# A change to a kernel

A Trainium2 kernel in Tile for eight cores. Each change is traced through the code before it is run; then its result is given, and at the end why.

## The inputs

From the reference program:

~~~python
D_MODEL = 1024
BATCH = 1
SEQ = 512
DEPTH = 1
HEAD_DIM = 64
N_HEADS = D_MODEL // HEAD_DIM
N_HEADS_A = N_HEADS // 2
N_HEADS_B = N_HEADS - N_HEADS_A
DILATED_CONFIGS = ((128, 1), (512, 4), (2048, 16))
BLOCK = 128
KV_RANK = D_MODEL // 8
IDX_HEADS = 8
IDX_DIM = 64
IDX_SCALE = (IDX_HEADS * IDX_DIM) ** -0.5
TOPK_MAX = 256
D_FF = -(-8 * D_MODEL // (3 * 256)) * 256
EPS = 1e-6
SPLITS = (N_HEADS_A * HEAD_DIM, N_HEADS_A * HEAD_DIM, N_HEADS_A * HEAD_DIM,
          N_HEADS_B * HEAD_DIM, KV_RANK,
          IDX_HEADS * IDX_DIM, IDX_DIM, IDX_HEADS)
D_IN = sum(SPLITS)
D_MIX = 2 * D_MODEL
D_CONV = D_MIX // 2
D_LRU = D_MIX - D_CONV
CONV_GROUPS = 8
LRU_HEADS = 8
LRU_HEAD_DIM = D_LRU // LRU_HEADS
CONV_KERNEL = 31
SHORT_CONV = 4
LRU_C = 8.0
D_IN_2 = 3 * D_CONV + 2 * D_LRU
_drawn_inputs = setup_float32
def setup_float32(seed=0):
    out = dict(first_inputs(seed))
    for name, value in second_inputs(seed + 1).items():
        if name != "x":
            out[name + "_2"] = value
    return out
def setup_float32(seed=0):
    import zlib
    import numpy as np
    out = dict(_drawn_inputs(seed))
    spreads = {}
    factors = {'b_ada': 3.321,
     'g_attn': 3.475,
     'kv_norm_g': 8.0,
     'g_ffn': 8.0,
     'dw_b_2': 6.475,
     'cln_g_2': 3.789,
     'cln_b_2': 8.0,
     'pw2_b_2': 7.011,
     'br_2': 46.048,
     'bi_2': 8.0}
    for name, (base, spread) in spreads.items():
        noise = np.random.default_rng([zlib.crc32(name.encode()), seed]).standard_normal(out[name].shape)
        drawn = base * np.exp(spread * noise) if base else spread * noise
        out[name] = __import__('jax').numpy.asarray(drawn.astype(out[name].dtype))
    for name, factor in factors.items():
        out[name] = (out[name] * factor).astype(out[name].dtype)
    return out
def setup_inputs():
    return {k: jnp.asarray(v).astype(jnp.bfloat16) for k, v in setup_float32(0).items()}
~~~

## The kernel

This version passes the check below. Parts that the changes do not touch are left out, as marked.

~~~python
import math
import numpy as np
import ml_dtypes
import concourse.bass as bass
from concourse import mybir
BF = mybir.dt.bfloat16
F32 = mybir.dt.float32
F32R = mybir.dt.float32r
AF = mybir.ActivationFunctionType
OP = mybir.AluOpType
AX = mybir.AxisListType
ALL = ("core_a", "core_b", "hbm")
NEG = -1.0e30
NBF = ml_dtypes.bfloat16
def input_shard_spec():
    return {
        "x": (None, ALL, None),
        "c": (None, ALL),
        "w_ada": (None, ALL, None),
        "c_2": (None, ALL),
        "mod_w_2": (None, ALL, None),
        "dw_w_2": (None, None, ALL),
# ... lines 23 to 31 left out
def _bf(a):
    return np.asarray(a, np.float32).astype(NBF)
def _consts():
# ... lines 35 to 60 left out
    for t in range(4):
        for hp in range(2):
            lb[np.arange(64), t, hp * 64 + np.arange(64)] = 1.0
            lb[64:66, t, hp * 64:(hp + 1) * 64] = sb[2 * t + hp]
    c["lb"] = _bf(lb.reshape(66, 512))
    q = np.arange(512)[:, None]
# ... lines 67 to 74 left out
    c["idrep"] = _bf(r)
    c["nident"] = _bf(-np.eye(128))
    return c
def kernel(tc, ins, outs):
# ... lines 79 to 82 left out
    pid_sp = nc.sync.partition_id()
    pid_gp = nc.gpsimd.partition_id()
    def exchange(*xs):
        with tc.collective(replica_groups=groups, shared_outs=[x[0] for x in xs], sems=len(xs)) as cc:
            ns = [cc.remote_dma_broadcast_einops(d, s, remote_sem=r, **p) for (d, s, p), r in zip(xs, cc.sems)]
            for (d, _, _), r, n in zip(xs, cc.sems, ns):
                cc.wait_inc(r, n, acquire=[d])
    AG = {"repeat": "R p f -> S p R f"}
    A2A = {"rearrange": "R p S f -> S p R f"}
    E_ = mybir.EngineType
    with tc.manual_schedule(engines={E_.PE, E_.Activation, E_.DVE, E_.SP}), \
            tc.sbuf_pool(name="sb", bufs=1) as sb, tc.psum_pool(name="ps", bufs=1) as ps:
        def T(name, shape, dt=BF, tag=None):
            return sb.tile(shape, dt, name=name, tag=tag or name)
        def bank(name="mm", dt=F32):
            return ps.tile([128, 512], dt, name=name, tag="mm", bufs=2)
        def bank4(name, dt=F32):
            return ps.tile([128, 512], dt, name=name, tag="pb", bufs=4)
        def bank1(name):
            return ps.tile([128, 512], F32, name=name, tag="acc", bufs=2)
        act = nc.scalar.activation
        tt = nc.vector.tensor_tensor
        ts = nc.vector.tensor_scalar
        stt = nc.vector.scalar_tensor_tensor
        mm = nc.tensor.matmul
        gts = nc.gpsimd.tensor_scalar
        gtt = nc.gpsimd.tensor_tensor
        gdma = nc.gpsimd.dma_start
        hist = []
        tiny = []
        sync = mybir.DependencyInfo(mybir.DependencyClass.Sync, mybir.DependencyReason.DATA)
        def ld(out, in_, win=4, after=None):
            i = nc.sync.dma_start(out=out, in_=in_)
            if len(hist) >= win:
                tc.add_manual_dep(i.ins, hist[-win].name, sync, reason="bounds the load queue ahead of the exchanges")
            if after is not None:
                tc.add_manual_dep(i.ins, after.ins.name, sync, reason="keeps the queue clear for an exchange")
            hist.append(i.ins)
            for _ in range(0 if len(hist) <= 26 else 1 if len(hist) < 36 else 2):
                if tiny:
                    o_, i_ = tiny.pop(0)
                    nc.sync.dma_start(out=o_, in_=i_)
        dmy = T("dmy", [128, 512])
        def warm(n, p=None):
            b_ = p if p is not None else bank("warm")
            for _ in range(n):
                mm(b_[:], lhsT=dmy[:, 0:128], rhs=dmy[:], start=True, stop=True)
        def fl(a):
            return a.rearrange("p a b -> p (a b)")
        def v3(a):
            return a.rearrange("p (a b) -> p a b", a=8)
        def bc(v, n=8):
            return v.unsqueeze(2).to_broadcast([128, n, 64])
        def bt(v, n=8):
            return v.unsqueeze(1).to_broadcast([128, n, 64])
        w_ada = T("w_ada", [128, 6144], tag="w_ada")
        nc.scalar.dma_start(out=w_ada[:, 0:1024], in_=ins["w_ada"][0, :, 0:1024])
        nc.scalar.preload_act_table_set("natural_log_exp_and_others")
        cT = T("cT", [128, 2])
        ld(cT[:, 0:1], ins["c"].rearrange("o p -> p o"))
        tiny.append((cT[:, 1:2], ins["c_2"].rearrange("o p -> p o")))
        xo = T("xo", [64, 1024], tag="xo")
        ld(xo[:], ins["x"][0])
        ld(w_ada[:, 1024:2048], ins["w_ada"][0, :, 1024:2048])
        identf = T("identf", [64, 64], F32)
        ld(identf[:], cst["identf"][:, :])
        ident = T("ident", [128, 128])
        gdma(out=ident[:], in_=cst["ident"][:, :])
        prow = {}
        def params(tile, names, row=0, q=None):
            for n in names:
                src = ins[n]
                src = src[0] if len(src.shape) == 2 else src[:]
                cnt = src.shape[0] // 128
                d = (tile[row:row + cnt, :], src.rearrange("(r p) -> r p", p=128))
                if q is None:
                    gdma(out=d[0], in_=d[1])
                else:
                    q.append(d)
                prow[n] = row
                row += cnt
        prm = T("prm", [57, 128])
        params(prm, ("b_ada", "g_attn", "kv_norm_g"))
        w_in = ins["w_in"][0].rearrange("(k p) c -> p k c", p=128)
        wx = T("wx", [128, 8, 584], tag="wx")
        wk2 = T("wk2", [128, 8, 2, 64], tag="wk2")
        for i in range(2):
            ld(wk2[:, :, i, :], w_in[:, :, 2688:2752], 6)
        for k in range(2):
            ld(wx[:, k], w_in[:, k, 2176:2760], 6)
        qa = T("qa", [70, 512], tag="qa")
        ka = T("ka", [70, 512], tag="ka")
        mb = T("mb", [66, 512], tag="mb")
        nident = T("nident", [128, 128])
        tiny.append((nident[:], cst["nident"][:, :]))
        tiny.append((ka[64:70, :], cst["kaug"][:, :]))
        tiny.append((mb[64:66, :], cst["kaug"][0:2, :]))
        prmb = T("prmb", [80, 128])
        params(prmb, ("g_ffn", "g_final", "norm_g_2", "mod_b_2", "final_g_2", "cln_g_2", "cln_b_2", "pw2_b_2"), 0, tiny)
        prmc = T("prmc", [8, 128])
        row = 0
        for n, cnt in (("sc_w_2", 4), ("sc_b_2", 1), ("br_2", 1), ("bi_2", 1), ("lam_2", 1)):
            tiny.append((prmc[row:row + cnt, :], ins[n][0] if cnt > 1 else ins[n][:, :]))
            prow[n] = row
            row += cnt
        dwb = T("dwb", [1, 128])
        tiny.append((dwb[:], ins["dw_b_2"][:, :]))
        dw4 = T("dw4", [32, 4, 32])
        nc.vector.memset(dw4[:], 0.0)
        for m_ in range(8):
            ns = 4 if m_ < 7 else 3
            tiny.append((dw4[4 * m_:4 * m_ + 4, 0:ns, :],
                         ins["dw_w_2"][0, 4 * m_:4 * m_ + ns, :].rearrange("s (g c) -> g s c", g=4)))
        idrep = T("idrep", [128, 32])
        tiny.append((idrep[:], cst["idrep"][:, :]))
        zz = T("zz", [128, 8192], tag="zz")
        wqc = zz[:, 0:5120].rearrange("p (k c) -> p k c", k=8)
        modw2 = zz[:, 5120:8192]
        qiT = T("qiT", [128, 4, 2, 64], F32, tag="qiT")
        nc.gpsimd.memset(qiT[:], 0.0)
        qb = T("qb", [128, 2, 4, 2, 64], tag="qb")
        nc.gpsimd.memset(qb[:], 0.0)
        nc.vector.memset(dmy[:], 0.5)
        ones = T("ones", [128, 128])
        nc.vector.memset(ones[:], 1.0)
        onef = T("onef", [128, 128], F32)
        nc.gpsimd.memset(onef[:], 1.0)
        eps = T("eps", [128, 1], F32)
        nc.vector.memset(eps[:], 1e-6)
        eps2 = T("eps2", [128, 1], F32)
        nc.vector.memset(eps2[:], 1e-12)
        lnh = T("lnh", [128, 1], F32)
        nc.vector.memset(lnh[:], math.log(0.5))
        ca = T("ca", [128, 2, 2])
        cth = T("cth", [128, 2], F32)
        def silu_c(i):
            e = cth[:, i:i + 1]
            ts(out=e, in0=cT[:, i:i + 1], scalar1=-1.0, scalar2=80.0, op0=OP.mult, op1=OP.min)
            act(e, e, AF.Exp)
            ts(out=e, in0=e, scalar1=1.0, scalar2=None, op0=OP.add)
            nc.vector.reciprocal(e, e)
            tt(out=e, in0=e, in1=cT[:, i:i + 1], op=OP.mult)
            nc.vector.tensor_copy(ca[:, i, 0:1], e)
            tt(out=ca[:, i, 1:2], in0=e, in1=ca[:, i, 0:1], op=OP.subtract)
        def rsqrt(dst, src, scale, bias):
            act(dst, src, AF.Ln, scale=scale, bias=bias)
            act(dst, dst, AF.Exp, scale=-0.5)
        silu_c(0)
        pm1 = bank("pm1")
        for j in range(16):
            mm(pm1[:, 2 * j:2 * j + 2], lhsT=w_ada[:, j * 128:(j + 1) * 128], rhs=ca[:, 0, :], start=True, stop=True)
        ssq = T("ssq", [64, 1], F32)
        xn = T("xn", [64, 1024], F32, tag="A4a")
        act(xn[:], xo[:], AF.Square, accum_out=ssq[:])
        rsqrt(ssq[:], ssq[:], 1.0 / 1024, eps[0:64])
        m1s = T("m1s", [128, 16], F32)
        i_ = nc.vector.tensor_reduce(out=m1s[:], in_=pm1[:, 0:32].rearrange("p (j i) -> p j i", i=2), axis=AX.X, op=OP.add)
        for k in range(2, 8):
            ld(wx[:, k], w_in[:, k, 2176:2760], 6, after=i_)
        cau = T("cau", [128, 256], F32)
        for hf_ in range(2):
            ld(cau[hf_ * 64:(hf_ + 1) * 64, :], cst["causal"][bass.ds(pid_sp * 64, 64), hf_ * 256:(hf_ + 1) * 256])
        dupi = T("dupi", [128, 64], F32)
        ld(dupi[:], cst["dupi"][:, :])
        for k in range(3):
            ld(wqc[:, k], w_in[:, k, 1536:2176], 6)
        ts(out=xn[:], in0=xo[:], scalar1=ssq[:], scalar2=None, op0=OP.mult)
        m1g = T("m1g", [128, 8, 16], F32)
        exchange((m1g[:], m1s[:], AG))
        pt = bank4("pt", dt=BF)
        nc.tensor.transpose(pt[:, 0:57], prm[:], ident[0:57, 0:57])
        pT = T("pT", [128, 57], F32)
        nc.scalar.copy(pT[:], pt[:, 0:57])
        tp = bank4("tp")
        for k in range(8):
            nc.tensor.transpose(tp[:, k * 64:(k + 1) * 64], xn[:, k * 128:(k + 1) * 128], identf[:])
        warm(5)
        def pc(n, c0=0, cn=1):
            r = prow[n] + c0
            return pT[:, r:r + cn]
        m1 = T("m1", [128, 16], F32)
        nc.vector.tensor_reduce(out=m1[:], in_=m1g[:].rearrange("p r f -> p f r"), axis=AX.X, op=OP.add)
        tt(out=m1[:], in0=m1[:], in1=pc("b_ada", 0, 16), op=OP.add)
        a1 = T("a1", [128, 8], F32)
        stt(out=a1[:], in0=m1[:, 8:16], scalar=1.0, in1=pc("g_attn", 0, 8), op0=OP.add, op1=OP.mult)
        hf = T("hf", [128, 8, 64], F32, tag="hf")
        hh = T("hh", [128, 2, 8, 64], tag="hh")
        hd = T("hd", [128, 2, 8, 2, 64], tag="A4c")
        for g in range(2):
            s_ = slice(4 * g, 4 * g + 4)
            tt(out=hf[:, s_], in0=v3(tp[:])[:, s_], in1=bc(a1[:, s_], 4), op=OP.mult)
            tt(out=hf[:, s_], in0=hf[:, s_], in1=bc(m1[:, s_], 4), op=OP.add)
            nc.scalar.copy(hh[:, 0, s_], hf[:, s_])
        for g in range(2):
            s_ = slice(4 * g, 4 * g + 4)
            tt(out=hh[:, 1, s_], in0=hf[:, s_], in1=hh[:, 0, s_], op=OP.subtract)
        for i in range(2):
            nc.vector.tensor_copy(hd[:, :, :, i, :], hh[:])
        def own(dst, w, first=True):
            for i in range(2):
                for k in range(8):
                    mm(dst, lhsT=w(k), rhs=hh[:, i, k, :], start=(first and i == 0 and k == 0),
                       stop=(i == 1 and k == 7), skip_group_check=not first)
        pki = bank4("pki")
        own(pki[:, 0:64], lambda k: fl(wk2[:, k]))
        kio = T("kio", [128, 64], F32)
        kio_copy = nc.scalar.copy(kio[:], pki[:, 0:64])
        kiT = T("kiT", [128, 8, 64], F32, tag="kiT")
        hg = T("hg", [128, 8, 8, 64], tag="hg")
        exchange((kiT[:], kio[:], AG), (hg[:].rearrange("p r a b -> p r (a b)"), fl(hh[:, 0]), AG))
        for k in range(3, 8):
            ld(wqc[:, k], w_in[:, k, 1536:2176], 4, after=kio_copy)
        wq = T("wq", [128, 8, 2, 64])
        wv = T("wv", [128, 8, 64])
        for i in range(2):
            ld(wq[:, :, i, :], w_in[:, :, bass.ds(pid_sp * 64 + i * 512, 64)], 3)
        ld(wv[:], w_in[:, :, bass.ds(pid_sp * 64 + 1024, 64)], 3)
        ld(qa[64:70, :], cst["qaug"][bass.ds(pid_sp * 6, 6), :])
        mska = T("mska", [128, 1024], tag="mska")
        ld(mska[:], cst["mska"][:, :], 3)
        w_uk = T("w_uk", [128, 4, 128])
        ld(w_uk[:], ins["w_uk"][0].rearrange("(t h) d r -> (h d) t r", h=2))
        w_uv = T("w_uv", [128, 8, 64])
        ld(w_uv[:], ins["w_uv"][0].rearrange("h r d -> r h d"))
        lb = T("lb", [66, 512], tag="lb")
        ld(lb[:], cst["lb"][:, :])
        for q in range(4):
            ld(w_ada[:, 2048 + q * 1024:3072 + q * 1024], ins["w_ada"][0, :, 2048 + q * 1024:3072 + q * 1024])
        for q in range(3):
            ld(modw2[:, q * 1024:(q + 1) * 1024], ins["mod_w_2"][0, :, q * 1024:(q + 1) * 1024])
        wo = T("wo", [128, 8, 1024], tag="wo")
        for t in range(8):
            ld(wo[:, t], ins["w_out"][0, t * 128:(t + 1) * 128, :], 6)
        wgu_d = ins["w_gu"][0].rearrange("(k p) (s c) -> p k s c", p=128, s=2)
        wgu = T("wgu", [128, 8, 2, 352], tag="wx")
        for k in range(8):
            ld(wgu[:, k], wgu_d[:, k, :, bass.ds(pid_sp * 352, 352)], 6)
        fs = (128, 128, 96)
        wdn = T("wdn", [128, 3, 8, 1024], tag="wdn")
        def ld_wdn(lo, hi, **kw):
            for i in range(lo, hi):
                t, r = divmod(i, 8)
                o = r * 352 + t * 128
                ld(wdn[0:fs[t], t, r], ins["w_down"][0, o:o + fs[t], :], **kw)
        ld_wdn(0, 14, win=6)
        wi2_d = ins["w_in_2"][0].rearrange("(k p) (s c) -> p k s c", p=128, s=5)
# ... lines 329 to 332 left out
        assert not tiny
        pwi = bank("pwi")
        for i in range(2):
            for k in range(8):
                mm(pwi[:, 0:8], lhsT=fl(hd[:, i, k]), rhs=wx[:, k, 576:584],
                   start=(i == 0 and k == 0), stop=(i == 1 and k == 7))
        wiP = T("wiP", [128, 4], F32)
        isc = 512.0 ** -0.5
        wv2 = pwi[:, 0:8].rearrange("p (t h) -> p t h", h=2)
        for hp in range(2):
            ts(out=wiP[hp * 64:(hp + 1) * 64, :], in0=wv2[hp * 64:(hp + 1) * 64, :, hp], scalar1=isc, scalar2=None, op0=OP.mult)
        wab = T("wab", [128, 4], F32)
        wsg = T("wsg", [128, 4], F32)
        ts(out=wsg[:], in0=wiP[:], scalar1=0.0, scalar2=2.0, op0=OP.is_ge, op1=OP.mult)
        ts(out=wsg[:], in0=wsg[:], scalar1=-1.0, scalar2=None, op0=OP.add)
        tt(out=wab[:], in0=wiP[:], in1=wsg[:], op=OP.mult)
        for u in range(2):
            pqi = bank1("pqi")
            for t in (2 * u, 2 * u + 1):
                own(pqi[:, (t % 2) * 64:(t % 2) * 64 + 64], lambda k: wx[:, k, t * 128:128 + t * 128], t % 2 == 0)
            for hp in range(2):
                s_ = slice(hp * 64, hp * 64 + 64)
                (nc.vector.tensor_copy if hp else nc.scalar.copy)(
                    qiT[s_, 2 * u:2 * u + 2, hp, :], pqi[s_, 0:128].rearrange("p (t b) -> p t b", t=2))
        rl = T("rl", [128, 2, 512], F32, tag="A4b")
        acc = T("acc", [128, 512], F32, tag="acc")
        for t in range(4):
            pl = bank4("pl")
            mm(pl[:], lhsT=fl(qiT[:, t]), rhs=fl(kiT[:]), start=True, stop=True)
            if t == 0:
                ts(out=acc[:], in0=pl[:], scalar1=0.0, scalar2=wiP[:, t:t + 1], op0=OP.max, op1=OP.mult)
            else:
                act(rl[:, t % 2], pl[:], AF.Relu, scale=wab[:, t:t + 1])
                for o in ((0, 512),) if t < 3 else ((0, 256), (256, 512)):
                    o = slice(*o)
                    stt(out=acc[:, o], in0=rl[:, t % 2, o], scalar=wsg[:, t:t + 1], in1=acc[:, o], op0=OP.mult, op1=OP.add)
        psc = bank("psc")
        for half in range(2):
            mm(psc[half * 64:(half + 1) * 64, 0:256], lhsT=dupi[:], rhs=acc[:, half * 256:(half + 1) * 256], start=True, stop=True)
        sc0 = T("sc0", [128, 256], F32, tag="sc0")
        tt(out=sc0[:], in0=psc[:, 0:256], in1=cau[:], op=OP.add)
        scf = T("scf", [64, 512], F32, tag="scf")
        nc.scalar.copy(scf[:, 0:256], sc0[0:64, :])
        nc.scalar.copy(scf[:, 256:512], sc0[64:128, :])
        pck = bank("pck")
        own(pck[:, 0:64], lambda k: wqc[:, k, 512:640])
        pqb = bank1("pqb")
        for t in range(4):
            own(pqb[:, t * 64:(t + 1) * 64], lambda k: wqc[:, k, t * 128:(t + 1) * 128], t == 0)
        cks = T("cks", [128, 64], F32)
        act(cks[:], pck[:, 0:64], AF.Square)
        ckf = T("ckf", [128, 64], F32)
        act(ckf[:], pck[:, 0:64], AF.Copy, scale=pc("kv_norm_g", 0, 1))
        pcs_ = bank("pcs_")
        mm(pcs_[:, 0:64], lhsT=onef[:], rhs=cks[:], start=True, stop=True)
        ckq = T("ckq", [128, 64], F32)
        rsqrt(ckq[:], pcs_[:, 0:64], 1.0 / 128, eps[:])
        gtt(out=ckf[:], in0=ckf[:], in1=ckq[:], op=OP.mult)
        ckg = T("ckg", [128, 8, 64], F32, tag="ckg")
        exchange((ckg[:], ckf[:], AG))
        top = T("top", [128, 128], F32)
        scw = T("scw", [128, 256], F32, tag="scw")
        state = {"r": 0, "cur": sc0}
        def rounds(n):
            for _ in range(n):
                r = state["r"]
                if r >= 16:
                    return
                t8 = top[:, r * 8:(r + 1) * 8]
                nc.vector.max(out=t8, in_=state["cur"][:])
                if r < 15:
                    nc.vector.match_replace(out=scw[:], in_to_replace=t8, in_values=state["cur"][:], imm_value=-3.0e38)
                    state["cur"] = scw
                state["r"] += 1
        pqk = bank1("pqk")
        for k in range(8):
            mm(v3(pqk[:]), lhsT=fl(wq[:, k]), rhs=hg[:, :, k, :], start=(k == 0), stop=(k == 7))
        act(qa[0:64, :], pqk[0:64, :], AF.Copy, scale=0.125)
        nc.scalar.copy(ka[0:64, :], pqk[64:128, :])
        pvt = bank("pvt")
        for k in range(8):
            mm(v3(pvt[0:64, :]), lhsT=wv[:, k], rhs=hg[:, :, k, :], start=(k == 0), stop=(k == 7))
        vT = T("vT", [64, 512], tag="vT")
        nc.scalar.copy(vT[:], pvt[0:64, :])
        pas = []
        for i in range(4):
            nk = 128 * (i + 1)
            pa = bank4("pa")
            mm(pa[:, 0:nk], lhsT=ident[:], rhs=mska[:, 512 - nk:512], start=True, stop=False)
            mm(pa[:, 0:nk], lhsT=ident[:], rhs=mska[:, 1024 - nk:1024], start=False, stop=False)
            mm(pa[:, 0:nk], lhsT=qa[:, i * 128:(i + 1) * 128], rhs=ka[:, 0:nk], start=False, stop=True)
            pas.append(pa)
        ptv = bank("ptv", dt=BF)
        for i in range(4):
            nc.tensor.transpose(ptv[:, i * 64:(i + 1) * 64], vT[:, i * 128:(i + 1) * 128], ident[0:64, 0:64])
        va = T("va", [128, 4, 64])
        pes, lss = [], []
        oaT = T("oaT", [64, 512], tag="oaT")
        qh = T("qh", [128, 256])
        qlT = T("qlT", [128, 8, 64], F32R, tag="qlT")
        ckT = T("ckT", [128, 512], F32R, tag="ckT")
        ckb = T("ckb", [128, 512], tag="ckb")
        nc.gpsimd.tensor_copy(ckb[:], fl(ckg[:]))
        dgs_ = []
        def a_exp(i):
            nk = 128 * (i + 1)
            nm = sb.tile([128, 1], F32, name="nm", bufs=4)
            nc.vector.tensor_reduce(out=nm[:], in_=pas[i][:, 0:nk], axis=AX.X, op=OP.max, negate=True)
            pe = sb.tile([128, 512], BF, name="pe", tag="peb", bufs=4)
            ls = sb.tile([128, 1], F32, name="ls", bufs=4)
            act(pe[:, 0:nk], pas[i][:, 0:nk], AF.Exp, bias=nm[:], accum_out=ls[:])
            pes.append(pe)
            lss.append(ls)
        def a_dg(i):
            nc.vector.reciprocal(lss[i][:], lss[i][:])
            dg = sb.tile([128, 128], BF, name="dg", tag="dgb", bufs=4)
            gts(out=dg[:], in0=ident[:], scalar1=lss[i][:], scalar2=None, op0=OP.mult)
            dgs_.append(dg)
        ptss = []
        def a_tr(i):
            nk = 128 * (i + 1)
            ptr = bank("ptr")
            for j in range(i + 1):
                mm(ptr[:, j * 128:(j + 1) * 128], lhsT=pes[i][:, j * 128:(j + 1) * 128], rhs=dgs_[i][:], start=True, stop=True)
            pts = sb.tile([128, 512], BF, name="pts", tag="pts", bufs=2)
            nc.scalar.copy(pts[:, 0:nk], ptr[:, 0:nk])
            ptss.append(pts)
        def a_o(i):
            for j in range(i + 1):
                mm(po[0:64, i * 128:(i + 1) * 128], lhsT=va[:, j], rhs=ptss[i][:, j * 128:(j + 1) * 128],
                   start=(i == 0), stop=(j == i), skip_group_check=True)
        silu_c(1)
        rounds(5)
        a_exp(0)
        rounds(1)
        a_exp(1)
        nc.scalar.copy(fl(va[:]), ptv[:, 0:256])
        nc.scalar.copy(ckT[:], fl(ckg[:]))
        nc.scalar.copy(qh[:], pqb[:, 0:256])
        mm(pqb[:, 0:256], lhsT=nident[:], rhs=qh[:], start=False, stop=True, skip_group_check=True)
        for hp in range(2):
            s_ = slice(hp * 64, hp * 64 + 64)
            nc.gpsimd.tensor_copy(qb[s_, 0, :, hp, :], qh[s_, :].rearrange("p (t b) -> p t b", t=4))
        rounds(1)
        a_dg(0)
        a_exp(2)
        for hp in range(2):
            s_ = slice(hp * 64, hp * 64 + 64)
            nc.scalar.copy(qb[s_, 1, :, hp, :], pqb[s_, 0:256].rearrange("p (t b) -> p t b", t=4))
        rounds(1)
        a_dg(1)
        a_exp(3)
        a_tr(0)
        a_tr(1)
        po = bank1("po")
        a_o(0)
        a_o(1)
        rounds(1)
        a_dg(2)
        rounds(1)
        a_dg(3)
        a_tr(2)
        pql = bank("pql")
        for t in range(4):
            for i in range(2):
                mm(pql[:, t * 128:(t + 1) * 128], lhsT=w_uk[:, t, :], rhs=fl(qb[:, i, t]), start=(i == 0), stop=(i == 1))
        act(fl(qlT[:]), pql[:], AF.Copy, scale=0.125)
        a_tr(3)
        pm2 = bank("pm2")
        for j in range(16, 48):
            mm(pm2[:, j:j + 1], lhsT=w_ada[:, j * 128:(j + 1) * 128], rhs=ca[:, 0, 0:1], start=True, stop=True)
        for j in range(24):
            mm(pm2[:, 48 + j:49 + j], lhsT=modw2[:, j * 128:(j + 1) * 128], rhs=ca[:, 1, 0:1], start=True, stop=True)
        m2s = T("m2s", [128, 56], F32)
        nc.scalar.copy(m2s[:], pm2[:, 16:72])
        m2g = T("m2g", [128, 8, 56], F32, tag="ckg")
        exchange((m2g[:], m2s[:], AG))
        pbs = []
        for t in range(4):
            pb = bank4("pb")
            mm(pb[:], lhsT=fl(qlT[:, 2 * t:2 * t + 2, :]), rhs=ckT[:], start=True, stop=False)
            pbs.append(pb)
        a_o(2)
        a_o(3)
        rounds(16)
        brev = T("brev", [64, 128], F32)
        nc.scalar.copy(brev[:, 8:128], top[64:128, 0:120][:, ::-1])
        nc.scalar.copy(brev[:, 0:8], top[64:128, 120:128][:, ::-1])
        nc.scalar.copy(oaT[:], po[0:64, :])
        oag = T("oag", [64, 8, 64])
        exchange((oag[:], oaT[:].rearrange("d (s t) -> d s t", s=8), {"rearrange": "R d S t -> S d R t"}))
        mrg = T("mrg", [64, 128], F32)
        thr = T("thr", [64, 1], F32)
        stt(out=mrg[:], in0=top[0:64, :], scalar=-1.0e29, in1=brev[:], op0=OP.max, op1=OP.max)
        nc.vector.tensor_reduce(out=thr[:], in_=mrg[:], axis=AX.X, op=OP.min)
        ts(out=mb[0:64, :], in0=scf[:], scalar1=thr[:], scalar2=NEG, op0=OP.is_lt, op1=OP.mult)
        ckn = T("ckn", [128, 4, 128], tag="ckn")
        pct = bank("pct", dt=BF)
        for i in range(4):
            nc.tensor.transpose(pct[:, i * 128:(i + 1) * 128], ckb[:, i * 128:(i + 1) * 128], ident[:])
        nc.scalar.copy(fl(ckn[:]), pct[:])
        pxt = bank("pxt", dt=BF)
        for j in range(8):
            nc.tensor.transpose(pxt[:, j * 64:(j + 1) * 64], xo[:, j * 128:(j + 1) * 128], ident[0:64, 0:64])
        x1 = T("x1", [128, 8, 64], F32, tag="qiT")
        nc.scalar.copy(fl(x1[:]), pxt[:])
        oa2 = T("oa2", [128, 4, 64])
        oav = oag[:].rearrange("d (t i) b -> d t i b", i=2)
        nc.gpsimd.tensor_copy(oa2[0:64], oav[:, :, 0, :])
        oa2_copy = nc.gpsimd.tensor_copy(oa2[64:128], oav[:, :, 1, :])
        PT = T("PT", [128, 4, 8, 64], tag="A4b")
        for t in range(4):
            mm(pbs[t][:], lhsT=lb[:, t * 128:(t + 1) * 128], rhs=mb[:], start=False, stop=True)
        pw = [bank1("pw"), bank1("pw")]
        def pw_a(g):
            for j in range(4 * g, 4 * g + 4):
                for t in range(4):
                    mm(pw[g][:, (j % 4) * 64:(j % 4) * 64 + 64], lhsT=wo[:, t, j * 128:(j + 1) * 128], rhs=oa2[:, t, :],
                       start=(t == 0 and j % 4 == 0), stop=False, skip_group_check=True)
        pebs, lsbs, ptbs = [], [], []
        def b_max(t):
            nmb = sb.tile([128, 1], F32, name="nmb", bufs=4)
            nc.vector.tensor_reduce(out=nmb[:], in_=pbs[t][:], axis=AX.X, op=OP.max, negate=True)
            peb = sb.tile([128, 512], BF, name="peb", tag="peb", bufs=4)
            lsb = sb.tile([128, 1], F32, name="lsb", bufs=4)
            act(peb[:], pbs[t][:], AF.Exp, bias=nmb[:], accum_out=lsb[:])
            pebs.append(peb)
            lsbs.append(lsb)
        def b_tr(t):
            nc.vector.reciprocal(lsbs[t][:], lsbs[t][:])
            dgb = sb.tile([128, 128], BF, name="dgb", tag="dgb", bufs=4)
            ts(out=dgb[:], in0=ident[:], scalar1=lsbs[t][:], scalar2=None, op0=OP.mult)
            ptb = bank("ptb")
            for j in range(4):
                mm(ptb[:, j * 128:(j + 1) * 128], lhsT=pebs[t][:, j * 128:(j + 1) * 128], rhs=dgb[:], start=True, stop=True)
            ptbs.append(ptb)
        def b_ev(t):
            dst = PT[:, :, 2 * t:2 * t + 2, :]
            srcp = ptbs[t][:].rearrange("p (j a b) -> p j a b", j=4, a=2)
            (nc.vector.tensor_copy if t % 2 == 0 else nc.scalar.copy)(dst, srcp)
        b_max(0)
        b_max(1)
# ... lines 575 to 589 left out
        pT2 = T("pT2", [128, 122], F32)
        nc.scalar.copy(pT2[:, 0:89], pt2[:, 0:89])
        act(pT2[:, 90:122], pt2[:, 90:122], AF.Copy, scale=0.5)
        b_ev(3)
        pw_a(0)
        pw_a(1)
        def pd(n, c0=0, cn=1):
            r = prow[n] + c0 + (80 if n in ("sc_w_2", "sc_b_2", "br_2", "bi_2", "lam_2") else 0)
            return pT2[:, r:r + cn]
# ... lines 599 to 603 left out
        ts(out=sp[:, 0:1], in0=lam, scalar1=-1.0, scalar2=0.0, op0=OP.mult, op1=OP.max)
        stt(out=sp[:, 1:2], in0=sp[:, 0:1], scalar=-2.0, in1=lam, op0=OP.mult, op1=OP.subtract)
        ol = T("ol", [128, 8, 64], tag="ol")
        obT = T("obT", [128, 4, 64])
        pols, pobs = [], []
        for g in range(2):
            pol = bank4("pol")
            for j in range(4):
                mm(pol[:, 0:256], lhsT=ckn[:, j], rhs=fl(PT[:, j, 4 * g:4 * g + 4]), start=(j == 0), stop=(j == 3))
            pols.append(pol)
        for g in range(2):
            (nc.scalar.copy if g else nc.vector.tensor_copy)(fl(ol[:, 4 * g:4 * g + 4]), pols[g][:, 0:256])
            pob = bank("pob")
            for h in range(4):
                s_ = slice((h % 2) * 64, (h % 2) * 64 + 64)
                mm(pob[s_, (h // 2) * 64:(h // 2) * 64 + 64], lhsT=w_uv[:, 4 * g + h, :], rhs=ol[:, 4 * g + h, :],
                   start=True, stop=True)
            pobs.append(pob)
        for g in range(2):
            (nc.scalar.copy if g else nc.vector.tensor_copy)(fl(obT[:, 2 * g:2 * g + 2]), pobs[g][:, 0:128])
        m2 = T("m2", [128, 56], F32)
        m2t = T("m2t", [128, 4, 56], F32)
        def after_heads(i):
            tc.add_manual_dep(i.ins, oa2_copy.ins.name, sync, reason="lets the head exchange go first")
        after_heads(gtt(out=m2t[:], in0=m2g[:, 0:4], in1=m2g[:, 4:8], op=OP.add))
        gtt(out=m2t[:, 0:2], in0=m2t[:, 0:2], in1=m2t[:, 2:4], op=OP.add)
        gtt(out=m2[:], in0=m2t[:, 0], in1=m2t[:, 1], op=OP.add)
        gtt(out=m2[:, 0:32], in0=m2[:, 0:32], in1=pc("b_ada", 16, 32), op=OP.add)
        gtt(out=m2[:, 32:56], in0=m2[:, 32:56], in1=pd("mod_b_2", 0, 24), op=OP.add)
        ga1, sh2, sc2, ga2 = (m2[:, i * 8:(i + 1) * 8] for i in range(4))
        shift, scale, gate = (m2[:, 32 + i * 8:40 + i * 8] for i in range(3))
        gf = pd("g_final", 0, 8)
        a2 = T("a2", [128, 8], F32)
        gts(out=a2[:], in0=sc2, scalar1=1.0, scalar2=None, op0=OP.add)
        gtt(out=a2[:], in0=a2[:], in1=pd("g_ffn", 0, 8), op=OP.mult)
        a3 = T("a3", [128, 8], F32)
        gts(out=a3[:], in0=scale, scalar1=1.0, scalar2=None, op0=OP.add)
        gtt(out=a3[:], in0=a3[:], in1=pd("norm_g_2", 0, 8), op=OP.mult)
        gtt(out=a3[:], in0=a3[:], in1=gf, op=OP.mult)
        g1p = T("g1p", [128, 8], F32)
        gts(out=g1p[:], in0=gate, scalar1=1.0, scalar2=None, op0=OP.add)
        lng = T("lng", [128, 16])
        after_heads(nc.gpsimd.tensor_copy(lng[:], pT2[:, r_:r_ + 16]))
        after_heads(gts(out=hb[:, 0:1], in0=pd("br_2"), scalar1=0.5, scalar2=None, op0=OP.mult))
        after_heads(gts(out=hb[:, 1:2], in0=pd("bi_2"), scalar1=0.5, scalar2=None, op0=OP.mult))
        gfe = T("gfe", [128, 8], F32)
        after_heads(gtt(out=gfe[:], in0=gf, in1=gf, op=OP.mult))
        gts(out=gfe[:], in0=gfe[:], scalar1=1e-6, scalar2=None, op0=OP.add)
        def col(p, j):
            n = len(p)
            b_ = j * n // 8 if n != 3 else (0, 0, 0, 0, 1, 1, 2, 2)[j]
            o = j - (min(i for i in range(8) if i * n // 8 == b_) if n != 3 else (0, 4, 6)[b_])
            return p[b_][:, o * 64:o * 64 + 64]
        def firsts(p):
            return {2: (0, 4), 3: (0, 4, 6), 4: (0, 2, 4, 6)}[len(p)]
        def evac(x, p, js, scale, base):
            for j in js:
                stt(out=x[:, j], in0=col(p, j), scalar=scale[:, j:j + 1], in1=base[:, j], op0=OP.mult, op1=OP.add)
        for g in range(2):
            for j in range(4 * g, 4 * g + 4):
                for t in range(4, 8):
                    mm(col(pw, j), lhsT=wo[:, t, j * 128:(j + 1) * 128], rhs=obT[:, t - 4, :], start=False, stop=(t == 7),
                       skip_group_check=True)
            evac(x1, pw, range(4 * g, 4 * g + 4), ga1, x1)
        tmp = T("tmp", [128, 8, 64], F32, tag="wq")
        sq = T("sq", [128, 8, 64])
        def sq_sum(x, p, lhs, st=True):
            for g in range(2):
                if st:
                    act(sq[:, 4 * g:4 * g + 4], x[:, 4 * g:4 * g + 4], AF.Square)
                for j in range(4 * g, 4 * g + 4):
                    mm(p, lhsT=lhs(j), rhs=sq[:, j, :], start=(j == 0), stop=(j == 7))
        def affine(h, x, a, r, sh):
            for j in range(8):
                ts(out=tmp[:, j], in0=x[:, j], scalar1=a[:, j:j + 1], scalar2=None, op0=OP.mult)
            for g in range(2):
                s_ = slice(4 * g, 4 * g + 4)
                tt(out=tmp[:, s_], in0=tmp[:, s_], in1=bt(r[:], 4), op=OP.mult)
                tt(out=h[:, s_], in0=tmp[:, s_], in1=bc(sh[:, s_], 4), op=OP.add)
        PIECES = ((0, 2), (2, 2), (4, 4))
        def ag3(dst, h):
            exchange(*((dst[:, p0 * 512:(p0 + n) * 512].rearrange("p (r f) -> p r f", r=8), fl(h[:, p0:p0 + n]), AG)
                       for p0, n in PIECES))
        def gk(dst, k):
            p0, n = [pc_ for pc_ in PIECES if pc_[0] <= k < pc_[0] + pc_[1]][0]
            return dst[:, p0 * 512:(p0 + n) * 512].rearrange("p (r a b) -> p r a b", r=8, a=n)[:, :, k - p0, :]
        pss = bank("pss")
        sq_sum(x1, pss[:, 0:64], lambda j: ones[:])
        r2 = T("r2", [128, 64], F32)
        rsqrt(r2[:], pss[:, 0:64], 1.0 / 1024, eps[:])
        act(sp[:, 1:2], sp[:, 1:2], AF.Exp)
        act(sp[:, 1:2], sp[:, 1:2], AF.Ln, bias=1.0)
        gtt(out=sp[:, 0:1], in0=sp[:, 0:1], in1=sp[:, 1:2], op=OP.add)
        gts(out=sp[:, 2:3], in0=sp[:, 0:1], scalar1=-4.0, scalar2=None, op0=OP.mult)
        gts(out=sp[:, 3:4], in0=sp[:, 0:1], scalar1=-8.0, scalar2=None, op0=OP.mult)
        nc.scalar.preload_act_table_set("silu_and_others")
        h2 = T("h2", [128, 8, 64], tag="wv")
# ... lines 701 to 703 left out
        warm(9)
        pgu = [(bank4("pg0"), bank4("pu0")), (bank4("pg1"), bank4("pu1")), (bank("pg2"), bank("pu2"))]
        for k0, k1 in ((0, 2), (2, 4), (4, 8)):
            for t in range(3):
                f = fs[t]
                for i in range(2):
                    for k in range(k0, k1):
                        last = mm(v3(pgu[t][i][0:f, :]), lhsT=wgu[:, k, i, t * 128:t * 128 + f], rhs=gk(gat, k),
                                  start=(k == 0), stop=(k == 7))
                        if t == 0 and i == 0 and k == 0:
                            gat_here = last
        ld_wdn(14, 24, win=3, after=gat_here)
        for s in (1, 0, 3, 4, 2):
            for k in range(0, 8, 4):
                ld(w_in2[:, s, k:k + 4], wi2_d[:, k:k + 4, s, bass.ds(pid_sp * 128, 128)], 3)
        ld(wr[:], ins["wr_2"][0, 0], 3)
        ld(wig[:], ins["wi_2"][0, 0], 3)
        pw2 = T("pw2", [128, 8, 1024], tag="wo")
        wo2a = T("wo2a", [128, 8, 1024], tag="zz")
        def ld_late(lo, hi, **kw):
            for i in range(lo, hi):
                w, k = divmod(i, 8)
                if w == 0:
                    ld(pw2[:, k], ins["pw2_w_2"][0, k * 128:(k + 1) * 128, :], **kw)
                else:
                    o = (2 - w) * 1024 + k * 128
                    ld((wo2b if w == 1 else wo2a)[:, k], ins["w_out_2"][0, o:o + 128, :], **kw)
        ld_late(0, 5, win=3)
        fa = T("fa", [128, 3, 8, 64], tag="A4c")
        fr = T("fr", [128, 3, 8, 64], tag="qb")
        for t in range(3):
            f = fs[t]
            sg = sb.tile([128, 512], BF, name="sg", tag="pts", bufs=2)
            act(sg[0:f, :], pgu[t][0][0:f, :], AF.Silu)
            tt(out=fl(fa[0:f, t]), in0=sg[0:f, :], in1=pgu[t][1][0:f, :], op=OP.mult)
        exchange(*((fr[0:fs[t], t], fa[0:fs[t], t], A2A) for t in range(3)))
        nc.scalar.preload_act_table_set("natural_log_exp_and_others")
        def later(i):
            tc.add_manual_dep(i.ins, gat_here.ins.name, sync, reason="keeps GpSimd free for the exchanges before it")
        gfs = T("gfs", [128, 8, 128], tag="wk2")
        for j in range(8):
            later(gts(out=gfs[:, j], in0=ones[:], scalar1=gfe[:, j:j + 1], scalar2=None, op0=OP.mult))
        py = [bank1("py"), bank1("py")]
# ... lines 747 to 776 left out
        later(gtt(out=D4[:], in0=idrep[:].unsqueeze(1).to_broadcast([128, 32, 32]),
            in1=pT2[:, 90:122].unsqueeze(2).to_broadcast([128, 32, 32]), op=OP.mult))
# ... lines 779 to 781 left out
        V = T("V", [128, 4, 544], tag="A4a")
# ... lines 783 to 786 left out
        def proj2(s, k0, k1):
            for k in range(k0, k1):
                m = mm(v3(secs[s][:]), lhsT=w_in2[:, s, k], rhs=gk(gat2, k), start=(k == 0), stop=(k == 7))
                if s == 1 and k == 0:
                    ld_late(5, 24, win=3, after=m)
# ... lines 792 to 798 left out
        stt(out=vp[:], in0=tg[:], scalar=1.0, in1=secs[0][:], op0=OP.add, op1=OP.mult)
# ... lines 800 to 833 left out
        tt(out=om[:], in0=al[:], in1=al[:], op=OP.mult)
        tt(out=sq[:], in0=vcr[:], in1=vcr[:], op=OP.mult)
# ... lines 836 to 846 left out
        tt(out=var[:], in0=mean[:], in1=mean[:], op=OP.mult)
        stt(out=var[:], in0=psm[:, 64:128], scalar=1.0 / 1024, in1=var[:], op0=OP.mult, op1=OP.subtract)
# ... lines 849 to 869 left out
        stt(out=it[:], in0=it[:], scalar=1.0, in1=xs[:], op0=OP.add, op1=OP.mult)
        tt(out=om[:], in0=om[:], in1=it[:], op=OP.mult)
# ... lines 872 to 874 left out
        tt(out=yl[:], in0=hs[:], in1=sls[:], op=OP.mult)
# ... lines 876 to 937 left out
~~~

## The check

Each version is built for the chip and then run in the instruction-level simulator with its race detector on. The run must end, and the outputs must be finite and agree with the reference within bounds. A version can fail by a data race, a semaphore race, a deadlock, NaN or inf, wrong values, a read of memory that it has not written, or a refusal by the build. The simulator fills memory that was never written with NaN and refuses most reads of bytes that still belong to an earlier tile. Tile gives a tile its slot at its first write; tiles of one tag take their slots in the order in which the code first writes them, while other ready work may be reordered; a deadlock over slots is found when the kernel is built. The race detector takes semaphore waits and drains, with what follows from them, as order. Queue order serves between TensorE's matmuls and transposes, except in the row-tile case below; on another engine it does not order a compute instruction's write after an earlier compute instruction's read, whatever the distance. It also counts as data races, when nothing orders them, two engines on one PSUM bank and 32-partition quadrant, reads included; two matmuls from different row tiles of one tiling mode into one bank and quadrant; and two Pool instructions in which different Q7 cores both read or both write the same 16 partitions, the cores being counted from each operand's start partition. A wait on an engine's compute instruction covers its earlier compute instructions. Most reads of SBUF or PSUM bytes last written under another tensor's name are refused, padding included.

## Change 1, to the kernel above

~~~diff
--- before.py
+++ after.py
@@ -166,9 +166,7 @@
         w_in = ins["w_in"][0].rearrange("(k p) c -> p k c", p=128)
         wx = T("wx", [128, 8, 584], tag="wx")
         wk2 = T("wk2", [128, 8, 2, 64], tag="wk2")
-        for i in range(2):
-            ld(wk2[:, :, i, :], w_in[:, :, 2688:2752], 6)
-        for k in range(2):
+        for k in range(3):
             ld(wx[:, k], w_in[:, k, 2176:2760], 6)
         qa = T("qa", [70, 512], tag="qa")
         ka = T("ka", [70, 512], tag="ka")
@@ -221,9 +219,8 @@
             act(e, e, AF.Exp)
             ts(out=e, in0=e, scalar1=1.0, scalar2=None, op0=OP.add)
             nc.vector.reciprocal(e, e)
-            tt(out=e, in0=e, in1=cT[:, i:i + 1], op=OP.mult)
-            nc.vector.tensor_copy(ca[:, i, 0:1], e)
-            tt(out=ca[:, i, 1:2], in0=e, in1=ca[:, i, 0:1], op=OP.subtract)
+            tt(out=ca[:, i, 0:1], in0=e, in1=cT[:, i:i + 1], op=OP.mult)
+            stt(out=ca[:, i, 1:2], in0=e, scalar=cT[:, i:i + 1], in1=ca[:, i, 0:1], op0=OP.mult, op1=OP.subtract)
         def rsqrt(dst, src, scale, bias):
             act(dst, src, AF.Ln, scale=scale, bias=bias)
             act(dst, dst, AF.Exp, scale=-0.5)
@@ -237,8 +234,10 @@
         rsqrt(ssq[:], ssq[:], 1.0 / 1024, eps[0:64])
         m1s = T("m1s", [128, 16], F32)
         i_ = nc.vector.tensor_reduce(out=m1s[:], in_=pm1[:, 0:32].rearrange("p (j i) -> p j i", i=2), axis=AX.X, op=OP.add)
-        for k in range(2, 8):
-            ld(wx[:, k], w_in[:, k, 2176:2760], 6, after=i_)
+        for i in range(2):
+            ld(wk2[:, :, i, :], w_in[:, :, 2688:2752], 6, after=i_)
+        for k in range(3, 8):
+            ld(wx[:, k], w_in[:, k, 2176:2760], 6)
         cau = T("cau", [128, 256], F32)
         for hf_ in range(2):
             ld(cau[hf_ * 64:(hf_ + 1) * 64, :], cst["causal"][bass.ds(pid_sp * 64, 64), hf_ * 256:(hf_ + 1) * 256])
@@ -412,8 +411,17 @@
         pvt = bank("pvt")
         for k in range(8):
             mm(v3(pvt[0:64, :]), lhsT=wv[:, k], rhs=hg[:, :, k, :], start=(k == 0), stop=(k == 7))
+        qh = T("qh", [128, 256])
+        nc.scalar.copy(qh[:], pqb[:, 0:256])
+        mm(pqb[:, 0:256], lhsT=nident[:], rhs=qh[:], start=False, stop=True, skip_group_check=True)
+        for hp in range(2):
+            s_ = slice(hp * 64, hp * 64 + 64)
+            nc.gpsimd.tensor_copy(qb[s_, 0, :, hp, :], qh[s_, :].rearrange("p (t b) -> p t b", t=4))
         vT = T("vT", [64, 512], tag="vT")
         nc.scalar.copy(vT[:], pvt[0:64, :])
+        for hp in range(2):
+            s_ = slice(hp * 64, hp * 64 + 64)
+            nc.scalar.copy(qb[s_, 1, :, hp, :], pqb[s_, 0:256].rearrange("p (t b) -> p t b", t=4))
         pas = []
         for i in range(4):
             nk = 128 * (i + 1)
@@ -422,14 +430,18 @@
             mm(pa[:, 0:nk], lhsT=ident[:], rhs=mska[:, 1024 - nk:1024], start=False, stop=False)
             mm(pa[:, 0:nk], lhsT=qa[:, i * 128:(i + 1) * 128], rhs=ka[:, 0:nk], start=False, stop=True)
             pas.append(pa)
+        qlT = T("qlT", [128, 8, 64], F32R, tag="qlT")
+        pql = bank("pql")
+        for t in range(4):
+            for i in range(2):
+                mm(pql[:, t * 128:(t + 1) * 128], lhsT=w_uk[:, t, :], rhs=fl(qb[:, i, t]), start=(i == 0), stop=(i == 1))
+        act(fl(qlT[:]), pql[:], AF.Copy, scale=0.125)
         ptv = bank("ptv", dt=BF)
         for i in range(4):
             nc.tensor.transpose(ptv[:, i * 64:(i + 1) * 64], vT[:, i * 128:(i + 1) * 128], ident[0:64, 0:64])
         va = T("va", [128, 4, 64])
         pes, lss = [], []
         oaT = T("oaT", [64, 512], tag="oaT")
-        qh = T("qh", [128, 256])
-        qlT = T("qlT", [128, 8, 64], F32R, tag="qlT")
         ckT = T("ckT", [128, 512], F32R, tag="ckT")
         ckb = T("ckb", [128, 512], tag="ckb")
         nc.gpsimd.tensor_copy(ckb[:], fl(ckg[:]))
@@ -461,24 +473,20 @@
             for j in range(i + 1):
                 mm(po[0:64, i * 128:(i + 1) * 128], lhsT=va[:, j], rhs=ptss[i][:, j * 128:(j + 1) * 128],
                    start=(i == 0), stop=(j == i), skip_group_check=True)
-        silu_c(1)
+        e = cth[:, 1:2]
+        gts(out=e, in0=cT[:, 1:2], scalar1=-1.0, scalar2=80.0, op0=OP.mult, op1=OP.min)
+        act(e, e, AF.Exp)
+        gts(out=e, in0=e, scalar1=1.0, scalar2=-1.0, op0=OP.add, op1=OP.pow)
+        gtt(out=ca[:, 1, 0:1], in0=e, in1=cT[:, 1:2], op=OP.mult)
         rounds(5)
         a_exp(0)
         rounds(1)
         a_exp(1)
         nc.scalar.copy(fl(va[:]), ptv[:, 0:256])
         nc.scalar.copy(ckT[:], fl(ckg[:]))
-        nc.scalar.copy(qh[:], pqb[:, 0:256])
-        mm(pqb[:, 0:256], lhsT=nident[:], rhs=qh[:], start=False, stop=True, skip_group_check=True)
-        for hp in range(2):
-            s_ = slice(hp * 64, hp * 64 + 64)
-            nc.gpsimd.tensor_copy(qb[s_, 0, :, hp, :], qh[s_, :].rearrange("p (t b) -> p t b", t=4))
         rounds(1)
         a_dg(0)
         a_exp(2)
-        for hp in range(2):
-            s_ = slice(hp * 64, hp * 64 + 64)
-            nc.scalar.copy(qb[s_, 1, :, hp, :], pqb[s_, 0:256].rearrange("p (t b) -> p t b", t=4))
         rounds(1)
         a_dg(1)
         a_exp(3)
@@ -492,11 +500,6 @@
         rounds(1)
         a_dg(3)
         a_tr(2)
-        pql = bank("pql")
-        for t in range(4):
-            for i in range(2):
-                mm(pql[:, t * 128:(t + 1) * 128], lhsT=w_uk[:, t, :], rhs=fl(qb[:, i, t]), start=(i == 0), stop=(i == 1))
-        act(fl(qlT[:]), pql[:], AF.Copy, scale=0.125)
         a_tr(3)
         pm2 = bank("pm2")
         for j in range(16, 48):
~~~

### Trace

**Step 1. The diff, hunk by hunk.**
- Hunks a and d: both `wk2` loads move behind `i_`. `wx[:, 2]` moves ahead of it. `wx` loads 3 to 7 lose their own `after=i_`.
- Hunk b: `silu_c` writes `ca[:, i, 0:1]` straight from `e*cT`. An `stt` with scalar `cT[:, i:i+1]` (bf16) makes the low part.
- Hunk e: `qh`, the `nident` matmul, and the Pool and Act copies into `qb` move up, beside `pvt` and `vT`. They touch `pqb` (tag "acc").
- Hunk f: `qlT` and `pql` (tag "mm") move between the `pa` loop and `ptv`.
- Hunk g: `silu_c(1)` becomes two Pool `gts`, one Act Exp and one Pool `gtt`. `ca[:, 1, 1:2]` is no longer written. The old `qh`, `qb` and `pql` places are removed.

**Step 2. Load queue.** `ld` counts: cT, xo, w_ada, identf make 4; three `wx` make 7; two `wk2` make 9; five `wx` make 14. Before it was 4+2+2+6 = 14. So `hist` lengths from `cau` on are unchanged, and the tiny list pops as before; `assert not tiny` sees the same count. At `wx[:, 2]`, len(hist) is 6 and win is 6, so it waits on hist[-6], the cT load, which depends on nothing later.

**Step 3. Can `after=i_` on `wk2` form a cycle?** `i_` reads `pm1`, which needs `w_ada[:, 0:2048]`, `cT[:, 0:1]` and `ca[:, 0, :]`. All those loads are ahead on SP or on the Act queue. SP is under `manual_schedule`, so the unmarked `wx` loads 3 to 7 are issued after the waiting `wk2` load; their destinations need no ordering with `i_` anyway. `wk2` is first read by `own(pki...)`, well after, with a dependency that Tile tracks on the same tile name. No cycle.

**Step 4. The arithmetic of `silu_c(0)`.** After `reciprocal`, e = 1/(1+exp(-c)). High part: bf16(e*c). Low part: `(e*cT) - hi`, with the product formed in fp32 as before. `cth` no longer holds the product; its printed readers are the silu lines alone. The read of `ca[:, i, 0:1]` after its write on DVE is a same-engine dependency, which Tile synchronises. Is a bf16 pointer scalar legal beside fp32 `in0`? The Trainium skill's VectorE page says a [P, 1] operand can be read at its own 1/2/4-byte dtype and is converted on load. There is one pointer scalar, so the shared-dtype rule is idle. `cT[:, 1:2]` would start at an even byte, and all operands start at partition 0. Legal.

**Step 5. The moved `qh` block, first written and read.** `pqb` is filled by `own` for t = 0..3, before `pqk`. Only t=0 starts the bank, so all four 64-column ranges end with their bits set. The "acc" order is pqi, pqi, pqb, pqk, po: `pqb` takes the first pqi's slot and `pqk` the other. Does `pqk`'s start clear `pqb`'s bits between `own` and the `nident` matmul? It is another bank, so no. The matmul with `start=False` adds -qh onto the sum, leaving the residue as before.

**Step 6. PE and Act order around it.** PE: pqk, pvt, nident, pa×4, pql, ptv. Act: qa, ka, qh, vT, two `qb` copies, qlT. `nident` waits for Act's `qh`, which waits only for earlier Act work and `pqb`. Act's `qb[s_, 1]` copies wait for `nident`; `vT` waits for `pvt`, ahead of `nident`. The `pa` matmuls wait for `qa` and `ka`, including rows 64:70 from SP. Act's `qlT` waits for `pql`. Every arrow points backwards. Same-bank accesses to `pqb` alternate Act read, PE write, Act read, each a tracked dependency on that tile, so no unsynchronised bank pair arises.

**Step 7. Are `nident` and `w_uk` loaded in time without a cycle?** `hist` reaches 25 after the last `wqc` load, 26 and 27 at `wq`. The pop at 27 is `cT[:, 1:2]`, at 28 (`wv`) `nident`, at 29 `ka` rows. `w_uk` follows `mska`. The only special wait ahead is `after=kio_copy`, which comes long before `qh` on Act. The slot-waiting `wgu` load (tag "wx") stands behind `w_uk`. SP holds no load needed here behind a later event.

**Step 8. Slots of tag "mm" (2).** Sequence by first write: pck, pcs_, pvt, pql, ptv, ptr0, ptr1, ptr2, ptr3, pm2. pvt takes pck's slot, freed by `cks` and `ckf`. pql takes pcs_'s, freed by the Ln of `ckq`. ptv takes pvt's, freed by `vT`. ptr0 takes pql's, freed by `qlT`, which precedes on Act. ptr1 takes ptv's, freed by the `va` copy, which stands on Act before ptr0's evacuation. ptr2 takes ptr0's, ptr3 takes ptr1's, pm2 takes ptr2's, each freed by its `pts` copy. Code order and first-write order agree on PE. `po` takes pqk's slot, whose last reader, the Act copy into `ka`, is earlier. No slot deadlock.

**Step 9. Does `pql` read all of `qb` written?** The memset on Pool covers the whole tile; `[s_, 0, :, hp]` comes from Pool and `[s_, 1, :, hp]` from Act, both ahead of `pql` in code. The Pool copy at partitions 64..127 runs on cores counted from 0, the memset there on cores 4 to 7: the same bytes, different cores, both writes. Is it ordered? Tile tracks the WAW on `qb`. Besides, the copy waits on Act's `qh`, which follows PE's use of `kiT`, a Pool exchange written later in the code than the memset; but Pool may be reordered, so the tracked dependency is what serves. The two copies touch different partitions.

**Step 10. The Pool silu.** Data: the first `gts` needs `cT[:, 1:2]` (tiny), Act Exp needs it, the second `gts` needs Act, the `gtt` follows. All span partitions 0..127 from start 0, so each core reads what it wrote itself. Column 1 of `cth` is untouched by DVE now, and column 0 by Pool. Could Act's Exp wait on a Pool instruction stuck behind a later Act result? Pool's order is chosen among ready work, so a `gts` with a ready load is not placed behind a later Act product. A Pool wait in the `ckg` exchange needs only remote cores' `ckf`, which precedes.

**Step 11. Legality and values of `pow`.** (x+1) lies between 1 and about 5e34 because of `min` 80; to the power -1 it stays finite and normal. The operands are SBUF, fp32, with immediates. The Trainium skill does not say whether GpSimd takes `pow` in `tensor_scalar`; no printed line refuses it, so this stays the open risk.

**Step 12. The dropped low part.** `ca[:, 1, 1:2]` is unwritten. The printed readers are `rhs=ca[:, 0, :]`, `ca[:, 0, 0:1]` and `ca[:, 1, 0:1]`, so nothing printed reads it. Left-out lines later could not be checked.

**Step 13. Names.** `qh` and `qlT` are now created before their only uses, and the old creations are deleted. `e` at kernel scope shadows nothing printed. No buffer grows.

**Step 14. Weighing.** No race, cycle or unwritten read was found. The riskiest new access is `pql` reading `qb` earlier, closed by the copies standing before it in code and tracked on the tile. What remains is builder acceptance of `pow` on Pool and of the bf16 scalar, the second supported by the skill. The forecast is a pass, with refusal by the build the next most likely.

Verdict before the run: it passes the check (chance of passing: 80 in 100).

### Result

The version was refused by the build.

~~~text
AssertionError: tensor_scalar on nc.gpsimd: op0=add and op1=pow must each be one of bypass, add, subtract, mult, max, min, is_equal, is_gt, is_ge, is_le, is_lt, the Pool engine's TENSOR_SCALAR op set (neuron-cc: NCC_IXCG966 "Instruction engine check failed (Pool)"; a bit-vector op pair is a Vector-engine-only form there, NCC_IBIR766). not_equal and the bit-vector ops run on nc.vector.tensor_scalar; divide, pow, mod and abs_max on neither engine's tensor_scalar
~~~

## Trying a fix

Step 11 named this risk: `op0=OP.add, op1=OP.pow` in the second `gts` of the inlined silu is refused because Pool's set lacks `pow`; `add` alone is legal. The reciprocal of 1+e must come elsewhere: ScalarE's Ln with bias 1.0, then Exp with scale -1.0, keeps it off VectorE.

~~~diff
--- before.py
+++ after.py
@@ -477,5 +477,6 @@
         gts(out=e, in0=cT[:, 1:2], scalar1=-1.0, scalar2=80.0, op0=OP.mult, op1=OP.min)
         act(e, e, AF.Exp)
-        gts(out=e, in0=e, scalar1=1.0, scalar2=-1.0, op0=OP.add, op1=OP.pow)
+        act(e, e, AF.Ln, bias=1.0)
+        act(e, e, AF.Exp, scale=-1.0)
         gtt(out=ca[:, 1, 0:1], in0=e, in1=cT[:, 1:2], op=OP.mult)
         rounds(5)
~~~

exp(-ln(1+e)) equals 1/(1+e), and both activation forms already occur, as `rsqrt` and the `sp` lines show. The remaining Pool operations, `mult` with `min` and the `gtt` product, are in the accepted sets. No tile is added, and the dependencies on `e` are tracked. The small table error vanishes beside bf16 rounding. A fault in the moved `qh` and `pql` blocks, hidden until now by the refusal, is the main remaining risk. Chance of passing: 85 in 100.

The patched version passed the check.

The run confirms that the refusal is gone and the whole changed version passes the check; the patched version was not run on a chip. The patch cures the fault, since the illegal instruction is replaced and column 1 of `cth` still stays off VectorE. It gives up the fused Pool call for two more ScalarE instructions. The moved `qh` and `pql` blocks were tested only together with the rest. The print shows no other Pool call with `pow`.

## Why change 1 failed

The rule comes from the build's message: both ops of a `tensor_scalar` on Pool must come from a fixed set, and `pow` is in neither engine's. `gts` is bound to `nc.gpsimd.tensor_scalar`. Moving the call to `ts` would not help, since the message excludes `pow` from `tensor_scalar` on Vector too. Neither order nor data matters. Before the change, `silu_c(1)` was protected because it inverted with `nc.vector.reciprocal(e, e)` after a plain add.

On a chip. The build refuses this version, so no program exists and nothing reaches a chip.

The trace in hindsight. Step 11 reached the right op and left it as the open risk. The false step is the forecast of a pass, which let "no printed line refuses it" stand for support. The printed code did show a warning: every `gts` printed in the kernel before the change uses only add or mult, and that print has no `OP.pow`; it inverts with `nc.vector.reciprocal` and takes inverse roots with Ln and Exp.

Step 10 checks data, cores and order, but not the ops. Its "Pool wait in the `ckg` exchange" for the remote cores' `ckf` is not made there: `cc.wait_inc(r, n, acquire=[d])` only declares the coming count and itself holds no engine; this core's later accesses to `ckg` wait for it. Step 7 calls `after=kio_copy` the only special wait ahead, but the two `wk2` loads with `after=i_` stand ahead as well; step 3 had covered those.

Step 1 gives wrong letters to the hunks after b: counted in the diff, the `wk2` loads move to hunk c, `qh` moves up in d, `qlT` and `pql` move in e, and the silu is inlined in f. What it says of their contents is not affected. Step 6 lists Act as "qa, ka, qh, vT, two `qb` copies, qlT", which matches the diff. Step 4 was idle for this result, and the patched version keeps the `stt` with a bf16 scalar and passes. Step 14 ranked a refusal by the build as the next most likely and named `pow` on Pool as unsettled, yet the verdict gave passing 80.

To carry over. When a change moves elementwise arithmetic to `nc.gpsimd.tensor_scalar`, check each of `op0` and `op1` against that instruction's op set; `pow` is outside it on both Pool and Vector, by the message. An op that no other call in the kernel uses on that engine is an open risk, not a closed step.
